# A change to a kernel

A Trainium2 kernel in raw Bass. Each change is traced through the code before it is run; then its result is given, and at the end why.

## The inputs

From the reference program:

~~~python
D_MODEL = 1024
BATCH = 1
SEQ = 512
DEPTH = 2
N_MIXERS = 2
N_POOL_LAYERS = (DEPTH + 1) // 2
N_MLA_LAYERS = DEPTH // 2
POOL_WINDOWS = (2, 4, 8, 16)
N_POOL_GROUPS = len(POOL_WINDOWS)
POOL_GROUP = D_MODEL // N_POOL_GROUPS
N_HEADS = D_MODEL // 128
QK_NOPE_DIM = 128
QK_ROPE_DIM = 64
V_HEAD_DIM = 128
Q_LORA_RANK = 3 * D_MODEL // 8
KV_LORA_RANK = D_MODEL // 8
QK_HEAD_DIM = QK_NOPE_DIM + QK_ROPE_DIM
ROPE_THETA = 10000.0
Q_BLOCK = 128
D_FF = ((8 * D_MODEL // 3 + 255) // 256) * 256
RMS_EPS = 1e-6
DEPTH_2 = 1
N_MIXERS_2 = 4
QBLOCK = 128
NORM_EPS = 1e-6
NEG_BIG = -1e30
F32 = jnp.float32
DA_HEADS = 8
DA_HEAD_DIM = 64
DA_IN_WIDTH = 3 * DA_HEADS * 2 * DA_HEAD_DIM
NSA_HEADS = 16
NSA_KV_GROUPS = 2
NSA_HEAD_DIM = 64
NSA_QBLOCK = 64
CMP_BLOCK = 32
CMP_STRIDE = 16
CMP_HIDDEN = 256
SEL_BLOCK = 64
N_SELECT = 8
WINDOW = 512
NSA_IN_WIDTH = NSA_HEADS * NSA_HEAD_DIM + 6 * NSA_KV_GROUPS * NSA_HEAD_DIM + 3 * NSA_HEADS
GDN_HEADS = 8
GDN_HEAD_DIM = 128
def setup_inputs(seed=0):
    out = dict(first_inputs(seed))
    for name, value in second_inputs(seed + 1).items():
        if name != "x":
            out[name + "_2"] = value
    return out
def setup_inputs(seed=0):
    import zlib
    import numpy as np
    out = dict(_drawn_inputs(seed))
    spreads = {}
    factors = {'mla_q_norm': 8.0,
     'mla_kv_norm': 6.359,
     'norm_ffn_2': 3.616,
     'da_q_norm_2': 3.797,
     'da_k_norm_2': 3.41,
     'da_subln_2': 3.66,
     'moe_b_group_2': 4.746,
     'moe_b_router_2': 7.007}
    for name, (base, spread) in spreads.items():
        noise = np.random.default_rng([zlib.crc32(name.encode()), seed]).standard_normal(out[name].shape)
        drawn = base * np.exp(spread * noise) if base else spread * noise
        out[name] = jnp.asarray(drawn.astype(out[name].dtype))
    for name, factor in factors.items():
        out[name] = (out[name] * factor).astype(out[name].dtype)
    return out
~~~

## The kernel

This version passes the check below. Parts that the changes do not touch are left out, as marked.

~~~python
from contextlib import ExitStack
from dataclasses import dataclass
import numpy as np
import concourse.bass as bass
from concourse import mybir
F32 = mybir.dt.float32
F32R = mybir.dt.float32r
I32 = mybir.dt.int32
U32 = mybir.dt.uint32
ALU = mybir.AluOpType
ACT = mybir.ActivationFunctionType
AX_X = mybir.AxisListType.X
P = 128
S = 512
T = S // P
# ... lines 16 to 18 left out
FC = F // P
# ... lines 20 to 40 left out
ERAW = 8
EUNITS = E * EU
# ... lines 43 to 69 left out
class NormSems:
# ... lines 71 to 78 left out
    lo: object
# ... lines 80 to 88 left out
PLAIN = 1
QUARTERED = FC - 2 * PLAIN
# ... lines 91 to 94 left out
TOKENS = {0: (0, 0), 2: (1, 0), 4: (1, 1)}
TURNED_SUMS = {1: 0, 3: 1, 5: 2, 6: 3}
# ... lines 97 to 118 left out
    earlier = np.arange(G)[None, :] < np.arange(G)[:, None]
# ... lines 120 to 135 left out
def build_program(nc, stream, experts, x, positions, gains, rows, lams, router, consts, band, out, moe_rows):
    ctx = ExitStack()
    with ctx:
# ... lines 139 to 150 left out
        PS = ctx.enter_context(nc.psum_tensor("PS", [P, 8, 512], F32))
# ... lines 152 to 159 left out
        AH = sb("AH", [P, C, S], F32R)
        AL = sb("AL", [P, C, S], F32R)
# ... lines 162 to 186 left out
        def split_hi(act, u, turn=0, at=0):
# ... lines 188 to 190 left out
            act.activation(unit_home(WH, u, at), raw[:, u % SLOTS, :], ACT.Copy).then_inc(unit_hi, 1)
# ... lines 192 to 199 left out
        def keep_busy(pe, bank, n, some=None):
            some = AL[:, 3, :] if some is None else some
            for _ in range(n):
                pe.matmul(PS[:, bank, :], some[:, 0:P], some[:, 0:512], start=True, stop=True)
        def square_tile(act, b, n, t, junk=None):
            act.wait_ge(b.added, n + 1)
            if junk is None:
# ... lines 207 to 218 left out
        def gain_tile(dve, b, n, t, rows_g, row):
            invert_tile(dve, b, n, t)
            if n >= 2:
                dve.wait_ge(b.turned, n - 1)
            dve.scalar_tensor_tensor(rows_g[:, n % 2, :], X[:, t, :], rstd[:, t:t + 1], row[:, :], ALU.mult,
                                     ALU.mult).then_inc(b.gained, 1)
        def turn_tile(pe, b, n, t, rows_g):
            pe.wait_ge(b.gained, n + 1)
            for c in range(C):
                mm = pe.transpose(PS[:, 2 * t + c // 4, (c % 4) * P:(c % 4 + 1) * P], rows_g[:, n % 2, c * P:(c + 1) * P],
                                  ident)
            mm.then_inc(b.turned, 1)
        def tile_banks(t):
            return PS[:, 2 * t:2 * t + 2, :].rearrange("p a (b s) -> p (a b) s", s=P)
        def tile_hi(act, b, n, t):
            act.wait_ge(b.turned, n + 1)
            act.activation(AH[:, :, t * P:(t + 1) * P], tile_banks(t), ACT.Copy).then_inc(b.hi, 1)
        def tile_lo(dve, b, n, t):
            dve.wait_ge(b.hi, n + 1)
            dve.tensor_tensor(AL[:, :, t * P:(t + 1) * P], tile_banks(t), AH[:, :, t * P:(t + 1) * P].bitcast(F32),
                              ALU.subtract).then_inc(b.lo, 1)
        def rejoin_tile(dve, b, rejoined, HF, t):
            cols = slice(t * P, t * P + P)
# ... lines 242 to 247 stand in the diff
        def through_latent_attention(held):
            tile_here = [sem(f"x_tile{t}_here") for t in range(T)]
            gains_here = sem("gains_here")
            consts_here = sem("consts_here")
            tables_here = sem("pool_tables_here")
            row_here = sem("pool_row_here")
            ffn_row_here = sem("ffn_row_here")
            copied = sem("constants_copied")
            warmed = sem("warmed")
            scaled = sem("pool_scaled")
            pooled = sem("pooled")
            p_hi = sem("pooled_hi")
            p_lo = sem("pooled_lo")
            w_scaled = sem("pool_w_scaled")
            w_hi = sem("pool_w_hi")
            mixed = sem("pool_mixed")
            b = norm_sems("n0")
            f = norm_sems("n1")
            v = norm_sems("n2")
            down_made = sem("f0_tile_made")
            mix_row_here = sem("mla_mix_row_here")
            mla_row_here = sem("mla_row_here")
            rope_in = sem("rope_in")
# ... lines 271 to 274 left out
            with nc.Block() as block, ExitStack() as tmp:
# ... lines 276 to 292 left out
                memory = hidden_memory("f0", tmp, 112, 112)
                rejoined = sem("f0rejoined")
# ... lines 295 to 312 left out
                def _(act):
# ... lines 314 to 324 left out
                                       scale=1.0 / D).then_inc(b.rooted, 1)
                    def pooled_hi(t):
                        act.wait_ge(pooled, t + 1)
                        act.activation(AH[:, :, t * P:(t + 1) * P], tile_banks(t), ACT.Copy).then_inc(p_hi, 1)
                    pooled_hi(0)
                    act.wait_ge(gains_here, 16)
                    act.wait_ge(w_scaled, 1)
                    for c in range(C):
                        w = slice(c * 256, (c + 1) * 256)
                        act.activation(unit_home(WH, 0, ASIDE)[:, w], raw[:, 0, w], ACT.Copy,
                                       scale=gain_col("mix0", c)).then_inc(unit_hi if c == C - 1 else w_hi, 1)
                    for t in range(1, T):
                        pooled_hi(t)
                    split_hi(act, 1, at=ASIDE)
                    act.wait_ge(consts_here, 16)
                    square_tile(act, f, 0, 0)
                    root_tile_eps(act, f, 0, 0)
                    square_tile(act, f, 1, 1)
                    root_tile_eps(act, f, 1, 1)
                    tile_hi(act, f, 0, 0)
                    tile_hi(act, f, 1, 1)
                    square_tile(act, f, 2, 2)
                    root_tile_eps(act, f, 2, 2)
                    split_hi(act, 2, at=ASIDE)
# ... lines 349 to 355 stand in the diff
                    dve.memset(warm[:, :].bitcast(F32), 1.0).then_inc(warmed, 1)
                    def scale_tile(t):
                        invert_tile(dve, b, t, t)
                        dve.tensor_scalar(xs[:, t, :], X[:, t, :], rstd[:, t:t + 1], None, ALU.mult).then_inc(scaled, 1)
                    for t in range(T - 1):
                        scale_tile(t)
                    def pooled_lo(t):
                        dve.wait_ge(p_hi, t + 1)
                        dve.tensor_tensor(AL[:, :, t * P:(t + 1) * P], tile_banks(t),
                                          AH[:, :, t * P:(t + 1) * P].bitcast(F32), ALU.subtract).then_inc(p_lo, 1)
                    dve.wait_ge(unit_landed[0], 16)
                    dve.wait_ge(row_here, 16)
                    w4 = raw[:, 0, :].rearrange("p (g k d) -> p g k d", g=4, k=2)
                    dve.tensor_tensor(w4, w4, scale_row[:, :].rearrange("p (g d) -> p g d", g=4).unsqueeze(2)
                                      .broadcast_to([P, 4, 2, 256]), ALU.mult).then_inc(w_scaled, 1)
                    scale_tile(T - 1)
                    pooled_lo(0)
                    for c in range(C):
                        w = slice(c * 256, (c + 1) * 256)
                        if c == C - 1:
                            dve.wait_ge(unit_hi, 1)
                        else:
                            dve.wait_ge(w_hi, c + 1)
                        ins = dve.scalar_tensor_tensor(unit_home(WL, 0, ASIDE)[:, w], raw[:, 0, w], gain_col("mix0", c),
# ... lines 380 to 405 left out
                    rejoin_tile(dve, f, rejoined, memory[5], 0)
                    rejoin_tile(dve, f, rejoined, memory[5], 1)
# ... lines 408 to 415 left out
                def _(pe):
# ... lines 417 to 448 left out
                    pe.wait_ge(f.lo, 1)
# ... lines 450 to 453 left out
                swiglu(block, "f0", U_FFN0, silu, memory, f, rejoined,
# ... lines 455 to 523 left out
        def hidden_memory(tag, where, before_sums, before_hidden):
            with ExitStack() as gone:
                if before_sums:
                    sb(tag + "sums_gap", [P, before_sums], F32, gone)
                TH = sb(tag + "TH", [P, 4, 4, 256], F32R, gone)
                with ExitStack() as soon:
                    TF = sb(tag + "TF", [P, 4, 4, 256], F32, soon)
                TL = sb(tag + "TL", [P, 4, 4, 256], F32R, gone)
# ... lines 532 to 534 left out
            FH = sb(tag + "FH", [P, FC, S], F32R, where)
            with ExitStack() as gone:
                HF = sb(tag + "HF", [P, FC, S], F32, gone)
            FL = sb(tag + "FL", [P, FC, S], F32R, where)
            return TH, TF, TL, part, FH, HF, FL
        def swiglu(block, tag, u0, silu, memory, entered, rejoined, meanwhile, leave):
            TH, TF, TL, part, FH, HF, FL = memory
# ... lines 542 to 546 left out
            plain_made = sem(tag + "plain_made")
# ... lines 548 to 552 left out
            m_made = sem(tag + "m_made")
# ... lines 554 to 559 left out
            rejoin = HF[:, 14:22, :]
# ... lines 561 to 571 left out
            def sum_at(k, s):
                if isinstance(s, int) and s == 0:
                    return HF[:, 6 + k, :].rearrange("p (c n) -> p c n", c=4)
                return plain[:, k // 2, 0:4, 256 + P * (k % 2):256 + P * (k % 2) + P]
            def landed(engine, s, odd):
                if isinstance(s, int):
                    engine.wait_ge(unit_landed[slot_of(odd)], 16 * ((u0 + 2 * PLAIN + s) // SLOTS + 1))
                else:
                    engine.wait_ge(unit_landed[slot_of(odd)],
                                   8 * (s - odd) + 16 * ((u0 + 2 * PLAIN + odd) // SLOTS + 1))
            def weight_sum(engine, k, s, odd):
                a11, a12, a21, a22 = (weights_of(odd, f, h) for f in range(2) for h in range(2))
                x, y, op = ((a21, a22, ALU.add), (sum_at(0, s), a11, ALU.subtract),
                            (a12, sum_at(1, s), ALU.subtract), (a11, a21, ALU.subtract))[k]
                if not (isinstance(s, int) and s == 0):
                    engine.wait_ge(q_lo, 7 * s - 7 + SUM_OF[k] + 1)
                if k == 0 or k == 3:
                    landed(engine, s, odd)
                else:
                    engine.wait_ge(summed, 4 * s + k)
                engine.tensor_tensor(sum_at(k, s), x, y, op).then_inc(summed, 1)
# ... lines 593 to 598 left out
            def output(odd, i, f_half, half):
# ... lines 600 to 602 left out
                if isinstance(i, int):
                    return HF[:, 2 * i + f_half, cols]
                return HF[:, bass.ds(2 * i + f_half, 1), cols].rearrange("p a s -> p (a s)")
# ... lines 606 to 613 left out
            def _(pool):
                pool.sem_inc(h_made, 2 * PLAIN)
            @block.sync
            def _(sp):
                for k in range(2, 2 * PLAIN + 2):
                    load_unit(sp, u0 + k)
                with nc.sync.Fori(1, n - PLAIN + 1) as i:
                    for k in range(2):
                        sp.wait_ge(q_lo, 14 * i + 7 * k - 7)
                        sp.dma_start(raw[:, slot_of(k), :], stream[bass.ds(2 * i + u0 + 2 * PLAIN + k, 1), :, :]
# ... lines 624 to 629 left out
            def _(pe):
# ... lines 631 to 634 left out
                        mm = product(pe, PS[:, to, tokens], WH[:, slot, w], WL[:, slot, w],
                                     AH[:, c, tokens], AL[:, c, tokens], c == 0, c == C - 1)
                    return mm
                for half in range(2):
                    tokens = slice(half * 256, half * 256 + 256)
                    pe.wait_ge(entered.lo, 2 * half + 2)
                    for part, name, made in ((0, "gate", gate_made), (1, "up", up_made)):
                        pe.wait_ge(unit_lo, u0 + part + 1)
                        for k in range(2):
                            mm = pair(part, k, tokens, 2 * part + k)
                            if half:
                                mm.then_inc(unit_used if k else made, 1)
                            elif (name, k) in meanwhile:
                                meanwhile[name, k](pe)
                def shake(bank, n):
                    for _ in range(n):
                        pe.matmul(PS[:, bank, 256:384], AL[:, 3, 0:P], AL[:, 3, 0:P], start=True, stop=True)
                def quarter_product(q, s, odd, to, start, stop):
                    for c in range(4):
                        if q in TURNED_SUMS:
                            hi, lo = TH[:, TURNED_SUMS[q], c, :], TL[:, TURNED_SUMS[q], c, :]
                        else:
                            hi, lo = (tokens_of(x, *TOKENS[q])[:, c, :] for x in (AH, AL))
# ... lines 658 to 663 stand in the diff
                        s = 2 * i - 2 * PLAIN + odd
                        pe.wait_ge(c_made, 4 * s + 4)
                        if odd:
                            pe.wait_ge(plain_made, 2)
                        pe.wait_ge(q_lo, 7 * s + 1)
                        quarter_product(0, s, odd, 0, True, True)
                        pe.wait_ge(t_lo, 1)
                        pe.wait_ge(q_lo, 7 * s + 2)
                        quarter_product(1, s, odd, 2, True, True)
                        pe.wait_ge(q_lo, 7 * s + 3)
                        quarter_product(2, s, odd, 1, True, True)
                        pe.wait_ge(t_lo, 2)
                        pe.wait_ge(q_lo, 7 * s + 4)
                        pe.wait_ge(copied, 4 * s + 1)
                        quarter_product(3, s, odd, 0, False, True)
                        pe.wait_ge(q_lo, 7 * s + 5)
                        pe.wait_ge(copied, 4 * s + 2)
                        quarter_product(4, s, odd, 2, False, True)
                        pe.wait_ge(t_lo, 3)
                        pe.wait_ge(q_lo, 7 * s + 6)
                        quarter_product(5, s, odd, 3, True, True)
                        pe.wait_ge(t_lo, 4)
                        pe.wait_ge(q_lo, 7 * s + 7)
# ... lines 687 to 696 left out
            def _(act):
                def quarter_hi(q, s, odd):
                    if q in SUMMED:
                        act.wait_ge(summed, 4 * s + SUMMED[q] + 1)
                    else:
                        landed(act, s, odd)
                    act.activation(quarter(WH, q), source(q, s, odd), ACT.Copy).then_inc(q_hi, 1)
                def sum_hi(k):
                    act.wait_ge(rejoined, T + k + 1)
                    act.activation(TH[:, k, :, :], t_plain(k), ACT.Copy).then_inc(t_hi, 1)
                def copy_out(k, odd, to):
                    act.activation(part[:, k, :], bank(odd, to), ACT.Copy).then_inc(copied, 1)
                def plain_silu(k):
                    if k:
                        act.wait_ge(unit_used, u0 + 1)
                    else:
                        act.wait_ge(gate_made, 1)
                    act.activation(silu[:, k, :], PS[:, k, :], ACT.Silu).then_inc(silu_made, 1)
                def down_hi(half):
                    u = u0 + 2 * n
                    w = slice(half * D, half * D + D)
                    act.wait_ge(unit_landed[u % SLOTS], 16 * (u // SLOTS + 1))
                    return act.activation(WH[:, u % SLOTS, w], raw[:, u % SLOTS, w], ACT.Copy)
                def silu_half(f_half, s):
                    act.wait_ge(c_made, 4 * s + (12 if f_half else 10))
                    act.activation(silu[:, f_half, :], silu[:, f_half, :], ACT.Silu).then_inc(silu_made, 1)
# ... lines 723 to 737 stand in the diff
                        silu_half(1, s - 1)
                    if following is not None:
                        act.wait_ge(m_made, 7 * s + 3)
                        quarter_hi(2, following, 1 - odd)
                    else:
# ... lines 743 to 750 stand in the diff
                        quarter_hi(4, following, 1 - odd)
                    else:
                        down_hi(1).then_inc(unit_hi, 1 + QUARTERED)
                    act.wait_ge(m_made, 7 * s + 6)
                    act.wait_ge(c_made, 4 * s + 8)
                    copy_out(3, odd, 3)
                    if following is not None:
                        quarter_hi(5, following, 1 - odd)
                    if not odd:
                        silu_half(0, s)
                    act.wait_ge(m_made, 7 * s + 7)
                    if following is not None:
                        quarter_hi(6, following, 1 - odd)
                    else:
                        u = u0 + 2 * n + 1
                        act.wait_ge(unit_landed[u % SLOTS], 16 * (u // SLOTS + 1))
                        act.activation(unit_home(WH, u), raw[:, u % SLOTS, :], ACT.Copy).then_inc(unit_hi, 1)
                act.activation(silu[:, 0, 0:1], ident[:, 0:1], ACT.Silu).then_inc(table_loaded, 1)
                act.wait_ge(table_loaded, 1)
                plain_silu(0)
                sum_hi(0)
                plain_silu(1)
                quarter_hi(0, 0, 0)
                quarter_hi(1, 0, 0)
                sum_hi(1)
                quarter_hi(2, 0, 0)
                quarter_hi(3, 0, 0)
# ... lines 778 to 787 stand in the diff
                unit(last, 1, None)
                h_high(2 * n - 2)
                h_high(2 * n - 1)
                h_high(0)
                h_high(1)
                for d in range(2, n):
                    split_hi(act, u0 + 2 * n + d)
                    if d < n - 1:
                        h_high(2 * DOWN_ORDER[d + 1])
                        h_high(2 * DOWN_ORDER[d + 1] + 1)
                act.activation(spare[:, 2:3], ident[:, 0:1], ACT.Sqrt).then_inc(table_loaded, 1)
            @block.vector
            def _(dve):
                def quarter_lo(q, s, odd):
                    dve.wait_ge(q_hi, 7 * s + q + 1)
                    dve.tensor_tensor(quarter(WL, q), source(q, s, odd), quarter(WH, q).bitcast(F32),
                                      ALU.subtract).then_inc(q_lo, 1)
                def sum_lo(k):
                    dve.wait_ge(t_hi, k + 1)
                    if k < 2:
                        dve.wait_ge(rejoined, T + k + 2)
                    dve.tensor_tensor(TL[:, k, :, :], t_plain(k), TH[:, k, :, :].bitcast(F32),
                                      ALU.subtract).then_inc(t_lo, 1)
                def token_sum(k, x, y):
                    dve.wait_ge(rejoined, T + (0 if k == 3 else k))
                    dve.tensor_tensor(t_plain(k), x, y, ALU.subtract).then_inc(rejoined, 1)
                def plain_h(k):
# ... lines 815 to 819 left out
                    dve.tensor_tensor(HF[:, k, :], silu[:, k, :], PS[:, 2 + k, :], ALU.mult).then_inc(plain_made, 1)
# ... lines 821 to 825 left out
                def h_low(j, count):
                    dve.wait_ge(h_hi, count)
                    dve.tensor_tensor(FL[:, j, :], HF[:, j, :], FH[:, j, :].bitcast(F32), ALU.subtract).then_inc(h_lo, 1)
                def multiply(i, s, f_half):
                    dve.wait_ge(silu_made, 2 * i + f_half + 1)
                    dve.wait_ge(c_made, 4 * s + (12 if f_half else 10))
                    dve.tensor_tensor(hidden(HF, i, f_half), hidden(HF, i, f_half), silu[:, f_half, :],
                                      ALU.mult).then_inc(h_made, 1)
                def unit(s, i, odd, following, after_it):
                    if following is not None:
                        quarter_lo(0, following, 1 - odd)
                        quarter_lo(1, following, 1 - odd)
                        weight_sum(dve, 1, following, 1 - odd)
                    dve.wait_ge(m_made, 7 * s + 3)
                    dve.wait_ge(copied, 4 * s + 1)
                    dve.tensor_tensor(output(odd, i, 0, 0), part[:, 0, :], bank(odd, 1), ALU.add).then_inc(c_made, 1)
                    if following is not None:
                        quarter_lo(2, following, 1 - odd)
                        weight_sum(dve, 2, following, 1 - odd)
                        quarter_lo(3, following, 1 - odd)
                    else:
                        h_low(2 * n - 4, 1)
                        dve.wait_ge(q_hi, 7 * QUARTERED + 1)
                        down_lo(0).then_inc(q_lo, 1)
                        h_low(2 * n - 3, 2)
                    dve.wait_ge(m_made, 7 * s + 5)
                    dve.wait_ge(copied, 4 * s + 3)
                    dve.tensor_tensor(output(odd, i, 0, 1), part[:, 2, :], bank(odd, 2), ALU.add).then_inc(c_made, 1)
                    if following is not None:
                        quarter_lo(4, following, 1 - odd)
                        weight_sum(dve, 3, following, 1 - odd)
                        quarter_lo(5, following, 1 - odd)
                    if odd:
                        multiply(i, s, 0)
                    if after_it is not None:
                        weight_sum(dve, 0, after_it, odd)
                    dve.wait_ge(m_made, 7 * s + 7)
                    dve.tensor_tensor(output(odd, i, 1, 1), part[:, 1, :], bank(odd, 0), ALU.add).then_inc(c_made, 1)
                    dve.wait_ge(copied, 4 * s + 4)
                    dve.tensor_tensor(output(odd, i, 1, 0), bank(odd, 0), part[:, 3, :], ALU.subtract).then_inc(c_made, 1)
                    if following is not None:
                        quarter_lo(6, following, 1 - odd)
                    else:
                        dve.wait_ge(unit_hi, u0 + 2 * n + 1)
# ... lines 870 to 877 stand in the diff
                sum_lo(0)
                quarter_lo(0, 0, 0)
                quarter_lo(1, 0, 0)
                token_sum(2, t_plain(1), tokens_of(rejoin, 1, 0))
                weight_sum(dve, 1, 0, 0)
                sum_lo(1)
                quarter_lo(2, 0, 0)
                quarter_lo(3, 0, 0)
                weight_sum(dve, 2, 0, 0)
                token_sum(3, tokens_of(rejoin, 1, 1), tokens_of(rejoin, 0, 1))
                sum_lo(2)
                quarter_lo(4, 0, 0)
                weight_sum(dve, 3, 0, 0)
# ... lines 891 to 900 stand in the diff
                        unit(s, i, odd, s + 1, s + 2)
                unit(last - 1, n - 1, 0, last, None)
                unit(last, n - 1, 1, None, None)
                split_lo(dve, u0 + 2 * n + 1)
                h_low(2 * n - 2, 3)
                h_low(2 * n - 1, 4)
                h_low(0, 5)
                h_low(1, 6)
                for d in range(2, n):
                    split_lo(dve, u0 + 2 * n + d)
                    if leave.meanwhile and d == 4:
                        leave.meanwhile(dve)
                    if d < n - 1:
                        h_low(2 * DOWN_ORDER[d + 1], 2 * d + 3)
                        h_low(2 * DOWN_ORDER[d + 1] + 1, 2 * d + 4)
        def root_tile_eps(act, b, n, t):
            act.wait_ge(b.summed, n + 1)
            act.activation(rstd[:, 4 + t:5 + t], rstd[:, t:t + 1], ACT.Sqrt, bias=const("eps"),
                           scale=1.0 / D).then_inc(b.rooted, 1)
        def rope_angles(dve, rope_in, angle, pos, posf, ang, turns):
            two_pi = 2.0 * np.pi
            c1 = 6.28125
            c2 = float(np.float32(int((two_pi - c1) * 2 ** 21) / 2 ** 21))
# ... lines 924 to 953 left out
        def mla_down(block, tmp, v, added_made, row_here, row, rows_g, mla_row, mla_row_here, angle, ang, rot, CTH, CTL,
# ... lines 955 to 988 left out
            def _(pe):
                def part(p, n, between=()):
# ... lines 991 to 996 left out
                    pe.wait_ge(v.lo, n + 1)
# ... lines 998 to 1032 left out
            def _(act):
# ... lines 1034 to 1045 left out
                def ct_hi(n):
                    t = ORDER[n]
                    act.wait_ge(turned, n + 1)
                    act.activation(ct(CTH, t), ct_banks(t), ACT.Copy).then_inc(hi, 1)
# ... lines 1050 to 1060 left out
                for part, done in ((slice(0, 1152), half_hi), (slice(1152, UNIT), unit_hi)):
                    act.activation(unit_home(WH, u, ASIDE)[:, part], raw[:, u % SLOTS, part], ACT.Copy).then_inc(done, 1)
# ... lines 1063 to 1081 left out
            def _(dve):
# ... lines 1083 to 1101 left out
                def lo(n):
# ... lines 1103 to 1131 left out
                lo(0)
                scale(3)
                lo(1)
                lo(2)
                split_lo(dve, U_MLA + 4)
                lo(3)
# ... lines 1138 to 1148 left out
        def mla_up(block, tmp, CTH, CTL, ct_lo, last_turn, rot, krot, kr_rotated, QN, QR, KN, KR, V, emptied):
# ... lines 1150 to 1218 left out
            def _(act):
                for n in range(0, last + 1, 2):
                    wait_made(act, n)
                    dst, scale = home(n)
                    act.activation(dst, bank(n), ACT.Copy, scale=scale).then_inc(emptied[0], 1)
# ... lines 1224 to 1252 left out
        def mla_attend(block, QN, KN, QR, KR, V, O, up_emptied):
# ... lines 1254 to 1263 left out
            with ExitStack() as tmp:
# ... lines 1265 to 1320 left out
                def _(act):
                    for i in range(N + 2):
# ... lines 1323 to 1330 left out
                        if 0 <= j < N:
# ... lines 1332 to 1334 left out
                            for m in range(2):
                                act.wait_ge(turned, 2 * j + m + 1)
                                act.activation(turned_probs[:, j % 2, m, 0:w], PS[:, 4 + m, 0:w],
                                               ACT.Copy).then_inc(copied, 1)
# ... lines 1339 to 1367 left out
        def second_swiglu_and_differential_attention(O, held):
# ... lines 1369 to 1381 left out
            with nc.Block() as block, ExitStack() as later:
# ... lines 1383 to 1406 left out
                def _(act):
                    for t in range(T):
                        act.wait_ge(turned, t + 1)
                        act.activation(AH[:, :, t * P:(t + 1) * P], tile_banks(t), ACT.Copy).then_inc(o_hi, 1)
# ... lines 1411 to 1413 left out
                def _(dve):
                    for t in range(T):
                        dve.wait_ge(o_hi, t + 1)
                        dve.tensor_tensor(AL[:, :, t * P:(t + 1) * P], tile_banks(t),
# ... lines 1418 to 1421 left out
                with ExitStack() as tmp:
# ... lines 1423 to 1429 left out
                    memory = hidden_memory("f1", tmp, 0, 0)
                    rejoined = sem("f1rejoined")
# ... lines 1432 to 1440 left out
                        unit_into(pe, 2, 1)
                        pe.wait_ge(unit_lo, u0 + 4)
                        unit_into(pe, 3, 0).then_inc(made, 1)
                        unit_into(pe, 3, 1).then_inc(made, 1)
                        unit_into(pe, 2, 2)
                        turn_tile(pe, f, 0, 0, rows_g)
                        unit_into(pe, 2, 3).then_inc(unit_used, 1)
                        turn_tile(pe, f, 1, 1, rows_g)
                        unit_into(pe, 3, 2).then_inc(made, 1)
                        unit_into(pe, 3, 3).then_inc(unit_used, 1)
                    @block.scalar
                    def _(act):
                        act.activation(spare[:, 3:4], ident[:, 0:1], ACT.Sqrt).then_inc(root_loaded, 1)
                        square_tile(act, f, 0, 0)
                        root_tile_eps(act, f, 0, 0)
                        square_tile(act, f, 1, 1)
                        root_tile_eps(act, f, 1, 1)
                        tile_hi(act, f, 0, 0)
                        split_hi(act, U_FFN1, at=ASIDE)
                        tile_hi(act, f, 1, 1)
                        split_hi(act, U_FFN1 + 1, at=ASIDE)
                        square_tile(act, f, 2, 2)
                        root_tile_eps(act, f, 2, 2)
# ... lines 1464 to 1470 stand in the diff
                            if t < T - 1:
                                dve.wait_ge(made, t + 1)
                            else:
                                dve.wait_ge(unit_used, u0 + 4)
                            dve.tensor_tensor(X[:, t, :], X[:, t, :],
                                              PS[:, 2 * t:2 * t + 2, :].rearrange("p a n -> p (a n)"),
                                              ALU.add).then_inc(f.added, 1)
                        add(0)
                        dve.wait_ge(row_here, 16)
                        gain_tile(dve, f, 0, 0, rows_g, ffn_row)
                        add(1)
                        gain_tile(dve, f, 1, 1, rows_g, ffn_row)
                        tile_lo(dve, f, 0, 0)
                        split_lo(dve, U_FFN1, at=ASIDE)
                        tile_lo(dve, f, 1, 1)
                        add(2)
                        add(3)
                        split_lo(dve, U_FFN1 + 1, at=ASIDE)
                        gain_tile(dve, f, 2, 2, rows_g, ffn_row)
                        gain_tile(dve, f, 3, 3, rows_g, ffn_row)
                        tile_lo(dve, f, 2, 2)
                        rejoin_tile(dve, f, rejoined, memory[5], 0)
                        rejoin_tile(dve, f, rejoined, memory[5], 1)
# ... lines 1494 to 1497 left out
                    swiglu(block, "f1", U_FFN1, silu, memory, f, rejoined,
# ... lines 1499 to 1539 left out
        def da_in(block, held, w, v, down_made, mix_row_here, mix_row, rows_g, QK, V, QT, KT, square, ls, unsloped, lam_ready, emptied, qk_emptied):
# ... lines 1541 to 1586 left out
            def _(pe):
                pe.wait_ge(v.lo, 1)
                pe.wait_ge(unit_lo, U_DA + 1)
                part_into(pe, 0, 0, 0)
                pe.wait_ge(v.lo, 2)
# ... lines 1592 to 1595 left out
                pe.wait_ge(v.lo, 3)
# ... lines 1597 to 1599 left out
                pe.wait_ge(v.lo, 4)
# ... lines 1601 to 1628 left out
            def last_out(act, k):
# ... lines 1630 to 1633 left out
                act.activation(V[:, ORDER[k], 512:1024], PS[:, bank(5, k), :], ACT.Copy).then_inc(emptied, 1)
            @block.scalar
            def _(act):
                def qk_out(n):
                    act.wait_ge(turned, n + 1)
                    dst, scale = home(n)
                    act.activation(dst, PS[:, n % 4, :], ACT.Copy, scale=scale).then_inc(qk_emptied[0], 1)
# ... lines 1641 to 1662 left out
                for b in range(6):
                    if b == 0:
# ... lines 1665 to 1667 left out
                        for half, done in ((slice(0, 1024), half_hi), (slice(1024, 2048), unit_hi)):
                            act.activation(WH[:, u % SLOTS, half], raw[:, u % SLOTS, half], ACT.Copy).then_inc(done, 1)
# ... lines 1670 to 1680 left out
                    for k in range(T if b < 5 else 0):
# ... lines 1682 to 1687 left out
                        if b < 4:
# ... lines 1689 to 1691 left out
                            act.activation(QK[:, t, b * 512:(b + 1) * 512], PS[:, bank(b, k), :],
                                           ACT.Copy).then_inc(emptied, 1)
                        else:
                            act.activation(V[:, t, 0:512], PS[:, bank(b, k), :], ACT.Copy).then_inc(emptied, 1)
# ... lines 1696 to 1789 left out
        def da_attend(block, QT, KT, V, O, buffer, total, stat, ls, held, lam_ready, v_here, qk_here, maxed, heads_out,
# ... lines 1791 to 1869 left out
            def _(act):
# ... lines 1871 to 1874 left out
                def head_out(h):
                    act.wait_ge(weighed, T * (h + 1))
                    act.activation(head_cols(h), PS[:, 6 + h % 2, :].rearrange("p (q d) -> p q d", q=T), ACT.Copy
                                   ).then_inc(heads_out, 1)
                for i in range(N + 6):
# ... lines 1880 to 1891 left out
                    if 0 <= j < N:
# ... lines 1893 to 1896 left out
                        act.activation(turned_probs[:, j % 2, 0:w], PS[:, 4 + j % 2, 0:w], ACT.Copy).then_inc(copied, 1)
# ... lines 1898 to 1990 left out
        def da_out(block, O, normal, normal_part, late_squared):
# ... lines 1992 to 2017 left out
            def _(act):
                for half in range(2):
                    act.wait_ge(heads_turned, half + 1)
                    act.activation(first_half(AH, half), first_bank(half), ACT.Copy,
                                   scale=gain_col("da_sub")).then_inc(heads_hi, 1)
                for t in range(1, T):
                    act.wait_ge(heads_turned, t + 2)
                    act.activation(AH[:, :, t * P:(t + 1) * P], tile_banks(t), ACT.Copy,
# ... lines 2026 to 2031 left out
            def _(dve):
                def lo_tile(t):
                    dve.wait_ge(heads_hi, t + 2)
                    dve.scalar_tensor_tensor(AL[:, :, t * P:(t + 1) * P], tile_banks(t), gain_col("da_sub"),
# ... lines 2036 to 2106 left out
        def route(block, m, qk_used, weighed, made, heads_lo, turn_heads):
# ... lines 2108 to 2270 left out
            def _(act):
                act.activation(m.before_r[:, :], const("before"), ACT.Copy).then_inc(tables, 1)
# ... lines 2273 to 2284 left out
                for t in range(last):
# ... lines 2286 to 2289 left out
                    act.activation(m.XT[:, t, :, :], tile_banks(t), ACT.Copy).then_inc(copied, 1)
                square_half(0)
                act.wait_ge(x_turned, 2 * last + 1)
                act.activation(m.XT[:, last, 0:4, :], PS[:, 2 * last, :].rearrange("p (c s) -> p c s", s=P),
                               ACT.Copy).then_inc(copied, 1)
# ... lines 2295 to 2299 left out
                act.activation(m.rows_g[:, last % 2, :], m.rows_g[:, last % 2, :], ACT.Copy,
# ... lines 2301 to 2468 left out
        def run_experts(block, m, counted, index_ready, shares_tabled, rows_stored, x_stored, act_rounds):
# ... lines 2470 to 2497 left out
            def _(sp):
# ... lines 2499 to 2501 left out
                with nc.sync.Fori(0, final) as i:
                    following = (i + 1) % (EUNITS // ERAW)
                    for j in range(ERAW):
                        sp.wait_ge(unit_lo, ERAW * i + j + 1)
                        sp.dma_start(eraw[:, j, :],
                                     experts[bass.ds(following, 1), j, :, :].rearrange("a p n -> p (a n)")
                                     ).then_inc(landed[j], 16)
            @block.tensor
            def _(pe):
                rounds = rounds_of(pe)
                with nc.Fori(0, rounds, engines=(mybir.EngineType.PE,), hint_back_edge=True) as r:
                    def unit(k):
                        pe.wait_ge(unit_lo, EUNITS * r + k + 1)
                        return WEH[:, k % ESLOTS, :], WEL[:, k % ESLOTS, :]
# ... lines 2516 to 2522 left out
                    def half_up(n, acc, k0, part):
                        wh, wl = unit(k0 + part)
# ... lines 2525 to 2540 left out
                    def down(n, part):
                        wh, wl = unit(down_unit(n) + part)
# ... lines 2543 to 2573 left out
            def _(act):
                act.activation(spare[:, 5:6], ident[:, 0:1], ACT.Silu).then_inc(table_loaded, 1)
                act.wait_ge(table_loaded, 1)
                with nc.scalar.Fori(0, act_rounds) as r:
                    def hi(k):
                        act.wait_ge(landed[k % ERAW], (EUNITS // ERAW * 16) * r + 16 * (k // ERAW + 1))
                        act.wait_ge(unit_used, EUNITS * r + k + 1)
                        act.activation(WEH[:, k % ESLOTS, :], eraw[:, k % ERAW, :], ACT.Copy).then_inc(unit_hi, 1)
                    def rows_out(n):
                        act.wait_ge(rows_turned, E * r + n + 3)
                        act.activation(GH[:, n % 2, :, :].rearrange("p (a b) s -> p a (b s)", a=2), PS[:, 3:5, :],
                                       ACT.Copy).then_inc(g_hi, 1)
# ... lines 2586 to 2589 left out
                    def h_out(n):
                        act.wait_ge(h_turned, E * r + n + 2)
                        act.activation(HH[:, :, :], PS[:, 2, :].rearrange("p (k s) -> p k s", s=P),
                                       ACT.Copy).then_inc(h_hi, 1)
                    def y_out(n):
                        act.wait_ge(unit_used, EUNITS * r + down_unit(n) + 2 + ESLOTS)
                        act.wait_ge(y_free, E * r + n + 1)
                        act.activation(y[:, n % 2, :], PS[:, 5:7, :].rearrange("p a n -> p (a n)"), ACT.Copy,
# ... lines 2598 to 2630 left out
            def _(dve):
                rounds = rounds_of(dve)
                with nc.vector.Fori(0, rounds) as r:
                    def lo(k):
# ... lines 2635 to 2650 left out
                    lo(0)
                    rows_out(0)
                    lo(1)
# ... lines 2654 to 2657 left out
                    lo(2)
                    lo(3)
                    rows_out(1)
                    for n in range(E):
                        after = up_unit(n) + 2
                        if n + 1 < E:
                            lo(after)
                            lo(after + 1)
                            gate_up(n)
                            lo(after + 2)
                            h_out(n)
                            lo(after + 3)
                            lo(after + 4)
                            lo(after + 5)
                            if n + 2 < E:
                                rows_out(n + 2)
                        else:
                            lo(after)
                            gate_up(n)
                            h_out(n)
                            lo(after + 1)
# ... lines 2679 to 2684 left out
            def _(pool):
# ... lines 2686 to 2695 left out
                with nc.gpsimd.Fori(0, rounds) as r:
# ... lines 2697 to 2727 left out
def lay_out(a):
# ... lines 2729 to 2741 left out
    for k, (lo, hi) in enumerate(MLA_PARTS):
        units[U_MLA + k, :, 0:(hi - lo) * 576] = w[:, lo:hi, :].reshape(P, (hi - lo) * 576)
# ... lines 2744 to 2795 left out
~~~

## The check

Each version is built for the chip and then run in the instruction-level simulator with its race detector on. The run must end, and the outputs must be finite and agree with the reference within bounds. A version can fail by a data race, a semaphore race, a deadlock, NaN or inf, wrong values, a read of memory that it has not written, or a refusal by the build. The simulator fills memory that was never written with NaN and refuses most reads of bytes that still belong to an earlier tile.

## Change 1, to the kernel above

~~~diff
--- before.py
+++ after.py
@@ -242,6 +242,8 @@
             dve.wait_ge(b.lo, t + 1)
             dve.tensor_tensor(HF[:, 14:22, cols], AH[:, :, cols].bitcast(F32), AL[:, :, cols].bitcast(F32),
                               ALU.add).then_inc(rejoined, 1)
+        def rejoin_turned(act, rejoined, HF, t):
+            act.activation(HF[:, 14:22, t * P:t * P + P], tile_banks(t), ACT.Copy).then_inc(rejoined, 1)
         def norm_sems(tag):
             return NormSems(*[sem(tag + name) for name in ("added", "summed", "meaned", "rooted", "inverted", "gained",
                                                            "turned", "hi", "lo")])
@@ -349,7 +351,9 @@
                     square_tile(act, f, 3, 3)
                     root_tile_eps(act, f, 3, 3)
                     tile_hi(act, f, 2, 2)
+                    rejoin_turned(act, rejoined, memory[5], 2)
                     tile_hi(act, f, 3, 3)
+                    rejoin_turned(act, rejoined, memory[5], 3)
                 @block.vector
                 def _(dve):
                     dve.memset(spare[:, 1:2], EPS).then_inc(warmed, 1)
@@ -658,6 +662,7 @@
                         mm = product(pe, bank(odd, to), quarter(WH, q)[:, c, :], quarter(WL, q)[:, c, :], hi, lo,
                                      start and c == 0, stop and c == 3, not start)
                     mm.then_inc(m_made, 1)
+                pe.wait_ge(rejoined, T)
                 shake(7, 3)
                 with nc.Fori(PLAIN, n, engines=(mybir.EngineType.PE,), hint_back_edge=True) as i:
                     for odd in range(2):
@@ -723,15 +728,26 @@
                 def h_high(j):
                     act.wait_ge(h_made, j + 1)
                     act.activation(FH[:, j, :], HF[:, j, :], ACT.Copy).then_inc(h_hi, 1)
-                def unit(s, odd, following):
+                def first_copy(s, odd):
                     act.wait_ge(m_made, 7 * s + 1)
                     act.wait_ge(c_made, 4 * s + 5)
                     copy_out(0, odd, 0)
-                    if following is not None:
-                        quarter_hi(0, following, 1 - odd)
+                def second_copy(s, odd):
                     act.wait_ge(m_made, 7 * s + 2)
                     act.wait_ge(c_made, 4 * s + 7)
                     copy_out(1, odd, 2)
+                def third_copy(s, odd):
+                    act.wait_ge(m_made, 7 * s + 4)
+                    copy_out(2, odd, 0)
+                def unit(s, odd, following, copied_ahead=False):
+                    if not copied_ahead:
+                        first_copy(s, odd)
+                    if following is not None:
+                        quarter_hi(0, following, 1 - odd)
+                    if copied_ahead:
+                        third_copy(s, odd)
+                    else:
+                        second_copy(s, odd)
                     if following is not None:
                         quarter_hi(1, following, 1 - odd)
                     if odd:
@@ -743,8 +759,8 @@
                         h_high(2 * n - 4)
                         down_hi(0).then_inc(q_hi, 1)
                         h_high(2 * n - 3)
-                    act.wait_ge(m_made, 7 * s + 4)
-                    copy_out(2, odd, 0)
+                    if not copied_ahead:
+                        third_copy(s, odd)
                     if following is not None:
                         quarter_hi(3, following, 1 - odd)
                         act.wait_ge(m_made, 7 * s + 5)
@@ -778,10 +794,14 @@
                 sum_hi(2)
                 act.wait_ge(unit_used, u0 + 2)
                 quarter_hi(4, 0, 0)
+                first_copy(0, 0)
+                sum_hi(3)
+                second_copy(0, 0)
                 quarter_hi(5, 0, 0)
-                sum_hi(3)
                 quarter_hi(6, 0, 0)
-                with nc.scalar.Fori(PLAIN, n - 1) as i:
+                unit(0, 0, 1, copied_ahead=True)
+                unit(1, 1, 2)
+                with nc.scalar.Fori(PLAIN + 1, n - 1) as i:
                     unit(2 * i - 2 * PLAIN, 0, 2 * i - 2 * PLAIN + 1)
                     unit(2 * i - 2 * PLAIN + 1, 1, 2 * i - 2 * PLAIN + 2)
                 unit(last - 1, 0, last)
@@ -870,8 +890,6 @@
                         down_lo(1).then_inc(unit_lo, 1 + QUARTERED)
                     if odd:
                         multiply(i, s, 1)
-                rejoin_tile(dve, entered, rejoined, HF, 2)
-                rejoin_tile(dve, entered, rejoined, HF, 3)
                 token_sum(0, tokens_of(rejoin, 0, 1), tokens_of(rejoin, 0, 0))
                 token_sum(1, tokens_of(rejoin, 1, 1), t_plain(0))
                 weight_sum(dve, 0, 0, 0)
@@ -891,10 +909,10 @@
                 quarter_lo(5, 0, 0)
                 sum_lo(3)
                 quarter_lo(6, 0, 0)
+                dve.wait_ge(m_made, 1)
+                weight_sum(dve, 0, 1, 1)
                 plain_h(0)
                 plain_h(1)
-                dve.wait_ge(m_made, 1)
-                weight_sum(dve, 0, 1, 1)
                 with nc.vector.Fori(PLAIN, n - 1) as i:
                     for odd in range(2):
                         s = 2 * i - 2 * PLAIN + odd
@@ -1464,7 +1482,9 @@
                         square_tile(act, f, 3, 3)
                         root_tile_eps(act, f, 3, 3)
                         tile_hi(act, f, 2, 2)
+                        rejoin_turned(act, rejoined, memory[5], 2)
                         tile_hi(act, f, 3, 3)
+                        rejoin_turned(act, rejoined, memory[5], 3)
                     @block.vector
                     def _(dve):
                         def add(t):
~~~

### Trace

1. Hunks in order.
 - `rejoin_turned`: new ACT copy of `tile_banks(t)` (PSUM banks 2t, 2t+1) into `HF[:, 14:22, t*P:...]`, increments `rejoined`.
 - f0 scalar block: called for tiles 2 and 3, after each `tile_hi`.
 - swiglu PE: `pe.wait_ge(rejoined, T)` before `shake(7, 3)`.
 - swiglu ACT: `unit` split into `first_copy`, `second_copy`, `third_copy` with a `copied_ahead` form; semaphores `m_made`, `c_made`, `copied`.
 - ACT prologue: two copies of unit 0 moved forward, `sum_hi(3)` before `quarter_hi(5)`, units 0 and 1 peeled, loop from `PLAIN + 1`.
 - DVE: rejoins of tiles 2 and 3 removed; `weight_sum(0, 1, 1)` before `plain_h`.
 - f1 scalar block: the same two `rejoin_turned` calls.

2. `rejoin_turned`, operands. ACT reads fp32 PSUM and writes fp32 SBUF. `tile_hi` copies the same `tile_banks(t)` view into `AH[:, :, t*P:(t+1)*P]`, the same [P, 8, 128] shape, so the form is legal. `tile_hi` for n = 2 has waited `turned >= 3`, so banks 4 and 5 are full; tile 3 waits 4 for banks 6 and 7. The value is the turned row itself, where the old path formed hi + lo from it, so the numbers agree closely.

3. Does the count on `rejoined` stay sound with two engines? Increments: DVE tiles 0 and 1, ACT tiles 2 and 3, then four from `token_sum`. The lowest printed wait is T = 4, and `token_sum(0)` waits `T + 0` before adding the fifth. So 4 needs all four tiles, in whatever order they land. `token_sum(1)` waits 5, `token_sum(2)` 6, and `sum_hi(k)` waits T + k + 1. No wait can be met by a substitute.

4. Removed DVE rejoins carried a wait on `b.lo` 3 and 4 because they read AL. The new source is PSUM, so AL is not needed. PE still waits `entered.lo` to `2 * half + 2` = 4 before the second plain half. The token sums read columns 256:512 of rows 14 to 21, written by ACT, guarded by `rejoined >= 4`.

5. Can PE overwrite banks 4 to 7 while ACT still reads them? The plain pairs write banks `2 * part + k`, 0 to 3. `shake(7, 3)` writes bank 7, and unit 0 follows. The `bank` helper is left out, but odd units alone wait `plain_made`, which fits even units on 4 to 7. Both come after `pe.wait_ge(rejoined, T)`; that line closes the write-after-read. The `meanwhile` turns are issued in half 0, and their bodies are left out.

6. Can two readers meet in one bank? `tile_lo(dve, f, 2, 2)` waits `b.hi >= 3`, which `tile_hi` of tile 2 raises; the next ACT instruction is `rejoin_turned(..., 2)`. DVE and ACT may therefore both read banks 4 and 5 with nothing between them, and again 6 and 7 for tile 3. The Trainium skill's PSUM page counts a ScalarE read with a VectorE read on one bank and quadrant as a collision on hardware. Both are reads, so there is no value hazard in memory order. Whether the simulator's detector counts read against read is not shown by any printed line. The exposure stays open as a risk.

7. Copies, counts. With unit s adding four to `c_made`, `silu_half(0, s)` waiting 4s + 10 after two sums implies a starting count of 8; the increment is left out. At s = 0 `first_copy` waits 5 and `second_copy` 7, both below 8. `copied` still rises in the order part 0, 1, 2, 3, so PE's waits for 1 and 2 and DVE's for 1, 3 and 4 name the same copies.

8. Is the moved wait on `m_made >= 1` circular? ACT has issued `quarter_hi(0..4)` and `sum_hi(0..2)` first. PE product 0 needs `q_lo >= 1`, which DVE's `quarter_lo(0, 0, 0)` gives without anything later from ACT. Then `sum_hi(3)` needs `rejoined >= 8` from `token_sum(3)`, whose DVE predecessors need only `q_hi` 4 and `t_hi` 2. `second_copy` waits `m_made >= 2`: PE needs `t_lo >= 1` and `q_lo >= 2`. DVE's `quarter_lo(5)` and `sum_lo(3)` then find `quarter_hi(5)` and `t_hi` 4. No cycle.

9. Unit 0 ahead. `quarter_hi(0, 1, 1)` overwrites the quarter read by product 0; `m_made >= 1` was already waited. It needs the sum from `weight_sum(0, 1, 1)`, which DVE reaches after `quarter_lo(6, 0, 0)`, and `q_hi` 7 is issued before. `third_copy` waits `m_made >= 4`: product 3 needs `t_lo` 2, `q_lo` 4 and `copied` 1, all earlier. It also covers `quarter_hi(1)`, which used to rely on 2. Product 4 needs `copied` 2, already given; `copy_out(3)` waits 6. Nothing hangs.

10. Loop bounds. FC = 22 gives n = 11, QUARTERED = 20, last = 19. The old ACT loop ran i = 1..9, s = 0..17. Now s = 0 and 1 are peeled and i = 2..9 covers 2..17, with 18 and 19 after. `unit(1, 1, 2)` takes the integer branch of `landed`: 16*((u0+4)//SLOTS+1) against the symbolic 16 + 16*((u0+2)//SLOTS+1), equal for two slots; the passing `last` already uses the integer branch. A middle trip i = 5 gives s = 8, 9 as before.

11. DVE order. `weight_sum(0, 1, 1)` keeps its `m_made >= 1` wait. `plain_h` later still precedes DVE's first write for unit 0, and PE's first odd unit waits `plain_made >= 2`, raised with no need of that unit. In f1 the two new calls stand in the same positions.

12. Weighing. Counts, order and values hold on the printed lines. The riskiest new access is the ACT read of banks 4 to 7: against PE it is closed by `pe.wait_ge(rejoined, T)`; against DVE's `tile_lo` it is read beside read, and would fail only if such sharing is reported as a bank conflict. The forecast is a pass, with that conflict as the chief doubt.

Verdict before the run: it passes the check (chance of passing: 66 in 100).

### Result

The version failed with a data race.

~~~text
PsumBankConflict: PSUM bank conflict (core 0): DVE READ(PS) and the earlier Activation READ(PS) both use PSUM bank 4, partitions 0-31, and nothing orders them: the earlier instruction is Activation instruction #37 and engine DVE is only synchronized with Activation instructions through #36.
Prior Instruction I-142 : ACT Activation out=[dt.float32@f0HF_set+7424:[[11264, 128], [512, 8], [1, 128]]] in=[dt.float32@PS_set+2048:[[4096, 128], [1, 1024]], 0, 1, 0] func=ActivationFunctionType.Copy  update:S[f0rejoined]++1
Current Instruction I-229 : DVE TensorTensor wait:S[n1hi]>=3 out=[dt.float32r@AL_set+256:[[4096, 128], [512, 8], [1, 128]]] in=[dt.float32@PS_set+2048:[[4096, 128], [1, 1024]], dt.float32@AH_set+256:[[4096, 128], [512, 8], [1, 128]]] op=AluOpType.subtract  update:S[n1lo]++1
~~~

## Trying a fix

Step 6 found this fault: Activation #37, I-142, is `rejoin_turned` of tile 2; DVE's I-229 is `tile_lo`, whose `n1hi` >= 3 covers Activation only through #36. Both read bank 4. A wait on `b.lo` orders them, also for tile 3 and `f1`, without delaying `tile_hi`.

~~~diff
--- before.py
+++ after.py
@@ -243,5 +243,6 @@
             dve.tensor_tensor(HF[:, 14:22, cols], AH[:, :, cols].bitcast(F32), AL[:, :, cols].bitcast(F32),
                               ALU.add).then_inc(rejoined, 1)
-        def rejoin_turned(act, rejoined, HF, t):
+        def rejoin_turned(act, b, rejoined, HF, t):
+            act.wait_ge(b.lo, t + 1)
             act.activation(HF[:, 14:22, t * P:t * P + P], tile_banks(t), ACT.Copy).then_inc(rejoined, 1)
         def norm_sems(tag):
@@ -352,7 +353,7 @@
                     root_tile_eps(act, f, 3, 3)
                     tile_hi(act, f, 2, 2)
-                    rejoin_turned(act, rejoined, memory[5], 2)
                     tile_hi(act, f, 3, 3)
-                    rejoin_turned(act, rejoined, memory[5], 3)
+                    rejoin_turned(act, f, rejoined, memory[5], 2)
+                    rejoin_turned(act, f, rejoined, memory[5], 3)
                 @block.vector
                 def _(dve):
@@ -1483,7 +1484,7 @@
                         root_tile_eps(act, f, 3, 3)
                         tile_hi(act, f, 2, 2)
-                        rejoin_turned(act, rejoined, memory[5], 2)
                         tile_hi(act, f, 3, 3)
-                        rejoin_turned(act, rejoined, memory[5], 3)
+                        rejoin_turned(act, f, rejoined, memory[5], 2)
+                        rejoin_turned(act, f, rejoined, memory[5], 3)
                     @block.vector
                     def _(dve):
~~~

Each ACT rejoin now follows DVE's `tile_lo` of its tile, so the two reads of a bank are ordered. Both `tile_hi` calls precede the waits, so `b.lo` can reach 3 and 4 without a cycle, and `pe.wait_ge(rejoined, T)` still protects banks 4 to 7. No tile or count is added. The remaining risk is a second fault in the reordered copies or the later `plain_h`, whose surroundings are partly left out. A pass is likely. Chance of passing: 82 in 100.

The patched version failed with a data race.

~~~text
RaceCondition: Single-core race (core 0)
WRITE(f0silu) without proper synchronization with prior op READ(f0silu) which is DVE instruction #66, but this WRITE is only synchronized with DVE instructions through #65.
Prior Instruction I-1994 : DVE TensorTensor wait:S[f0up_made]>=1 out=[dt.float32@f0HF_set:[[11264, 128], [1, 512]]] in=[dt.float32@f0silu_set:[[1024, 128], [1, 512]], dt.float32@PS_set+1024:[[4096, 128], [1, 512]]] op=AluOpType.mult  update:S[f0plain_made]++1
Current Instruction I-2038 : DVE TensorTensor wait:S[f0copied]>=R[DVE_tmp_2035] out=[dt.float32@f0silu_set:[[1024, 128], [1, 256]]] in=[dt.float32@f0part_set:[[1024, 128], [1, 256]], dt.float32@PS_set+2560:[[4096, 128], [1, 256]]] op=AluOpType.add  update:S[f0c_made]++1
~~~

### A second try, on top of the first

The bank 4 fault is gone; a hidden one from the change shows. I-1994, DVE #66, is `plain_h(0)` reading `silu`; I-2038 is unit 0's first output, writing `silu` from `part` and bank 5. Its `m_made` and `copied` waits do not vouch for #66: PE waits for `plain_made` only on odd units. Formerly `weight_sum(dve, 0, 1, 1)` followed both `plain_h` calls; ACT's `quarter_hi(0, 1, 1)` waited for that sum, and DVE's `quarter_lo` for `q_hi`, so DVE learned that they had finished. The change put the sum first, which fits #65, so that chain stops before `plain_h`. A repair must show both reads complete. Waiting for `plain_made` >= 2 before the loop does so, keeps the sum early and serves `f0` and `f1`.

~~~diff
--- before.py
+++ after.py
@@ -915,4 +915,5 @@
                 plain_h(0)
                 plain_h(1)
+                dve.wait_ge(plain_made, 2)
                 with nc.vector.Fori(PLAIN, n - 1) as i:
                     for odd in range(2):
~~~

`plain_h(0)` and `plain_h(1)` each raise `plain_made` once, ahead of the new wait, so it must reach 2 and covers the reads of both halves of `silu`. They need only the gate, up and silu counts of the plain units, so no cycle arises and no count changes. A further gap in the copies moved ahead could still show, since the run stopped in unit 0; otherwise the checked orderings point to a pass. Chance of passing: 82 in 100.

The patched version passed the check.

The pass confirms both added orderings together, in `f0` and `f1`; it was not run on a chip. They cure both faults. Placing both rejoins after `tile_hi` of tile 3 was not tested alone. "ACT's `quarter_hi(0, 1, 1)` waited for that sum" rests on the left-out `SUMMED`, and the printed lines speak against it: a unit's first output is product 0 plus product 2, both on plain token quarters, as for two unsummed weight quarters. The order of the DVE lines fits quarter 1 as the one that takes sum 0. In print, `weight_sum(dve, 1, 1, 1)` waits for `summed` 5. The waits of `plain_h` stand partly in left-out lines, so that they close no cycle rests on the pass.

## Why change 1 failed

The first fault falls under the Trainium skill's PSUM page: two engines may not access one bank and quadrant at once, reads against reads included. Before the change, DVE made the rejoin from AH and AL in SBUF, so ACT made no second read of these banks there.

The second falls under a rule that the race detector applies on one engine too, here DVE: an instruction that overwrites bytes needs a wait or an explicit drain that covers the completion of an earlier reader. Standing earlier in DVE's program is not enough. Before the change, both `plain_h` calls preceded `weight_sum(dve, 0, 1, 1)`. The `weight_sum(dve, 1, following, 1 - odd)` of unit 0 then waited for `summed` to reach 5, the count which that sum raised, so DVE had a completion later than both reads before it wrote `silu`.

A chip would be exposed to the first fault too: the page gives a ScalarE read with a VectorE read as raising `PSUM_COLLISION` on 20 of 20 overlapping executes, with mostly wrong data for colliding readers. This kernel was not run on one.

The trace in hindsight. Step 6 found the exact pair, the wait of 3 and the banks, and cited the page, then left it open: "Whether the simulator's detector counts read against read is not shown by any printed line." The page names read with read explicitly; step 12 nevertheless forecast a pass. Its sentence "Counts, order and values hold on the printed lines" is false for this pair, and the second run shows it false for `silu` as well.

Step 4 is incomplete. It says the removed `b.lo` waits were there "because they read AL" and that "AL is not needed". The moved read is of PSUM, and that wait would also have kept it behind `tile_lo`.

Step 11 is incomplete too. That `plain_h` "still precedes DVE's first write for unit 0" is true of program order. It does not ask which wait shows the read of `silu` complete before that write, nor what waited for the sum that used to follow.

Step 9 says that `quarter_hi(0, 1, 1)` "needs the sum from `weight_sum(0, 1, 1)`". No printed line shows this, and the first output, product 0 plus product 2, suggests that quarter 0 is not summed.

The counts in step 3, the closed write-after-read in step 5 and the absence of a cycle in steps 8 and 9 agree with the pass of the patched version.

To carry over. When a copy is moved to another engine and reads a PSUM bank directly, list every other engine's access to that bank and quadrant, reads included, and require that semaphore waits order each pair, directly or through a chain; a removed wait may be what did so. When two instructions of one engine are swapped, check which later waits used the second one's completion to cover the first.
